# A change to a kernel

A Trainium2 kernel in raw Bass. Each change is traced through the code before it is run; then its result is given, and at the end why.

## The inputs

From the reference program:

~~~python
D_MODEL = 1024
BATCH = 1
SEQ = 512
DEPTH = 1
MEM_LEN = 256
HG_HEADS = 4
HG_KEY_DIM = 128
HG_VAL_DIM = 128
HG_KW = HG_HEADS * HG_KEY_DIM
HG_VW = HG_HEADS * HG_VAL_DIM
HG_CHUNK = 64
ATT_Q_HEADS = 8
ATT_KV_HEADS = 2
ATT_GROUP = ATT_Q_HEADS // ATT_KV_HEADS
ATT_HEAD_DIM = 64
ATT_QW = ATT_Q_HEADS * ATT_HEAD_DIM
ATT_KVW = ATT_KV_HEADS * ATT_HEAD_DIM
WINDOW = 128
ATT_BLOCK = 128
ROPE_THETA = 500000.0
ROT_DIM = ATT_HEAD_DIM // 4
MEM_HEADS = 4
MEM_HEAD_DIM = D_MODEL // MEM_HEADS
D_FF = 2816
CONV_WIDTH = 3
NORM_EPS = 1e-6
IN_SPLITS = (HG_KW, HG_KW, HG_KW, HG_VW, HG_VW, ATT_QW, ATT_KVW, ATT_KVW, D_MODEL, D_MODEL)
IN_COLS = sum(IN_SPLITS)
SPLIT_IDX = [int(c) for c in np.cumsum(IN_SPLITS)[:-1]]
CHUNK = 64
Q_BLOCK = 128
EPS = 1e-6
MLA_HEADS = 8
MLA_NOPE = 64
MLA_ROPE = 32
MLA_V = 64
MLA_Q_RANK = 384
MLA_KV_RANK = 256
ROPE_BASE = 10000.0
MLA_WIDTH = MLA_HEADS * MLA_V
DSA_HEADS = 8
DSA_HEAD_DIM = 64
DSA_WIDTH = DSA_HEADS * DSA_HEAD_DIM
def setup_inputs(seed=0):
    out = dict(first_inputs(seed))
    for name, value in second_inputs(seed + 1).items():
        if name != "x":
            out[name + "_2"] = value
    return out
def setup_inputs(seed=0):
    import zlib
    import numpy as np
    out = dict(_drawn_inputs(seed))
    spreads = {}
    factors = {'norm_mix': 4.625,
     'lower_bounds': 3.299,
     'hg_norm': 6.87,
     'attn_sink': 8.0,
     'norm_mem': 8.0,
     'norm_mem_kv': 8.0,
     'norm_ffn': 3.68,
     'conv_b': 8.0,
     'final_norm': 2.766,
     'norm_g_2': 4.432,
     'g_q_lat_2': 8.0,
     'g_kv_lat_2': 8.0}
    for name, (base, spread) in spreads.items():
        noise = np.random.default_rng([zlib.crc32(name.encode()), seed]).standard_normal(out[name].shape)
        drawn = base * np.exp(spread * noise) if base else spread * noise
        out[name] = __import__('jax').numpy.asarray(drawn.astype(out[name].dtype))
    for name, factor in factors.items():
        out[name] = (out[name] * factor).astype(out[name].dtype)
    return out
~~~

## The kernel

This version passes the check below. Parts that the changes do not touch are left out, as marked.

~~~python
from contextlib import ExitStack
import numpy as np
import concourse.bass as bass
from concourse import mybir
F32, F32R, I32 = mybir.dt.float32, mybir.dt.float32r, mybir.dt.int32
ACT = mybir.ActivationFunctionType
ALU = mybir.AluOpType
AX = mybir.AxisListType
P = 128
S = 512
ST = S // P
D = 1024
# ... lines 13 to 29 left out
RUN = 32
# ... lines 31 to 38 left out
IDXW_SCALE = IDX_HEADS ** -0.5
# ... lines 40 to 59 left out
MEM_ORDER = [("k", 0, 0), ("k", 0, 1), ("q", 0, 0), ("q", 0, 1)] + [m for step in MEM_STEPS for m in step]
# ... lines 61 to 75 left out
for _name, _need in STREAM:
    FIRST[_name] = len(ENDS)
    for _k in _need:
        _slots += _k
        ENDS.append(_slots)
FULL, REST = divmod(_slots, RAW)
SLOTS = (FULL + (REST > 0)) * RAW
def running(table):
    at, n = {}, 0
    for name, count in table:
        at[name] = n
        n += count
# ... lines 88 to 92 left out
SPLIT, _ = running([("mix", DC), ("rec", 4), ("att", 4), ("merged", DC), ("memory", DC), ("mem", DC),
                    ("mem_out", DC), ("ffn", DC), ("hidden", FC), ("mix2", DC), ("q_lat", 3),
                    ("c_kv", 2), ("y_a", 4), ("y_b", 4), ("merged2", DC)])
IN_BANKS = {SPLIT[n] + c for n in ("mix", "merged", "memory", "mem", "ffn", "hidden", "mix2", "q_lat", "merged2")
            for c in range({"hidden": FC, "q_lat": 3}.get(n, DC))}
NORMS = ["mix", "memory", "mem", "ffn", "final", "mix2", "q_lat", "c_kv", "out"]
CHUNKS = {n: {"q_lat": 3, "c_kv": 2}.get(n, DC) for n in NORMS}
SQUARE, _ = running([(n, CHUNKS[n]) for n in NORMS[1:]])
ADDED, _ = running([(n, CHUNKS[n] - 1) for n in NORMS[1:]])
TURNED, _ = running([(f"head{h}", 1) for h in range(HG_HEADS)] + [("v_a", 1)] + [(f"mem{h}", 2) for h in range(MEM_HEADS)]
                    + [("v_b", 4)])
SILU, _ = running([("q_r", 4), ("g_r", 4), ("z_a", 4), ("z_b", 4)])
HALF_DONE, _ = running([("rec_mix", DC // 2), ("att_mix", DC // 2), ("uq", 3), ("ukv_k", 3), ("ukv_v", 3),
                        ("a_mix", DC // 2), ("b_mix", DC // 2)])
ROTATE, _ = running([("first", 5), ("second", 3)])
# ... lines 108 to 110 left out
    return 0, i + 1
KINDS = {
    "window": dict(heads=[0, 4, 1, 5, 2, 6, 3, 7], keys=band, per_round=8, banks=1, out="att", group=2),
    "memory": dict(heads=list(range(MEM_HEADS)), keys=lambda i: (0, 2), per_round=4, banks=2, out="mem_out", group=1),
    "mla": dict(heads=list(range(8)), keys=causal, per_round=8, banks=1, out="y_a", group=2),
    "dsa": dict(heads=list(range(8)), keys=causal, per_round=8, banks=1, out="y_b", group=2),
}
KINDS["window"]["serves"] = [(1, slice(0, S)), (0, slice(0, 2 * P)), (2, slice(P, S)), (3, slice(2 * P, S))]
# ... lines 119 to 132 stand in the diff
    n = range(a // size, (b - 1) // size + 1)
    return [(items[i], max(a - size * i, 0), min(b - size * i, size)) for i in n]
VALUE_STEPS = [[("v_b", 0)], [("v_b", 1)], [("v_b", 2), ("v_b", 3)], [("v_b", 4), ("v_b", 5)], [("v_b", 6)], [("v_b", 7)]]
def dsa_pieces(s):
    if s < 8:
        return pieces(6 * s, 6 * s + 6, DSA_ITEMS[2:8], BLK)
    whole = [(item, 0, BLK) for item in VALUE_STEPS[s - 8]] if s < 14 else []
    return whole + (pieces(4 * (s - 12), 4 * (s - 11), DSA_ITEMS[16:18], BLK) if s >= 12 else [])
def dsa_done(s):
    return [item for item, a, b in dsa_pieces(s) if b == BLK]
def mix_pieces(s):
    out = []
    for n in range(16 + 72 * s // 16, 16 + 72 * (s + 1) // 16):
        p, w = divmod(n, 24)
        k, i = (4 * p + w // 8, w % 8) if w < 16 else (4 * p + 2 + (w - 16) // 4, w % 4)
        out.append((k, i))
# ... lines 149 to 153 left out
NORM_LAG = 1
# ... lines 155 to 165 left out
def build(nc, stream, xT, memT, pos, vecs, ident_d, const_r, const_a, const_d, sink_d, relb_d, gvec, x1_d, out_d):
    with ExitStack() as ctx:
# ... lines 168 to 174 left out
        def place(name, shape, dt=F32, at=None):
            size = 4 * int(np.prod(shape[1:]))
            off = aligned(size) if at is None else at
            assert off + size <= 229344, (name, off + size)
            if at is None:
                top[0] = off + size
            return nc.alloc_sbuf_tensor_at(name, shape, dt, offset=off)
# ... lines 182 to 189 left out
        ident = place("ident", [P, P])
# ... lines 191 to 194 left out
        sums0 = aligned()
        sums = place("sums", [P, S])
        std = place("std", [P, S])
        rstd0 = aligned()
        rstd = place("rstd", [P, S])
        nt0 = aligned()
        nt = place("nt", [P, 2, S])
# ... lines 202 to 208 stand in the diff
        ocol = place("ocol", [P, 16])
        tick = place("tick", [P, 2])
        warm = place("warm", [P, len(NORMS) + 2])
        g12 = place("g12", [P, DC])
        OVER = top[0] = aligned()
        cA = place("cA", [P, COLS_A])
        cR = place("cR", [P, COLS_R], F32R)
# ... lines 216 to 279 left out
        u0 = aligned()
# ... lines 281 to 283 left out
        uH = place("uH", [P, DC, S], F32R, at=u0)
        uL = place("uL", [P, 5, S], F32R, at=u0 + 4 * 8 * S)
        eps = place("eps", [P, P], at=u0 + 4 * 13 * S)
# ... lines 287 to 342 left out
        def bank(b):
            return pair[b // 2][:, S * (b % 2):S * (b % 2) + S]
# ... lines 345 to 391 left out
        a_sc, a_max, a_neg, a_exp, a_prob, a_turn, a_pt, a_pv = (
# ... lines 393 to 443 left out
        def _(pe):
            mm = nc.tensor.matmul
# ... lines 446 to 452 left out
            def norm_sum(name, width=S):
# ... lines 454 to 456 left out
                mm(bank(7)[:, :width], ones[:, :], sums[:, :width], start=True, stop=True).then_inc(sum_done, 1)
# ... lines 458 to 470 left out
            def weight(r, j):
                cs = slice(P * j, P * j + P)
# ... lines 473 to 475 left out
            def project_two(stage, xs, inputs):
                g = FIRST[stage]
                outs, slots = [open_bank(g), open_bank(g + 1)], []
                order = [(0, 0), (0, 1), (1, 0), (1, 1)] + [(n, k) for k in range(2, len(xs)) for n in range(2)]
# ... lines 480 to 501 left out
            def turn_chunk(stage, raw, at, k, tiles=ST):
                out_of_bank(pe, FIRST[stage] + raw)
                out = open_bank(FIRST[stage] + at)
                for t in range(tiles):
                    cs = slice(P * t, P * t + P)
# ... lines 507 to 527 left out
            def rotate(name, n, src, raw, perm, at=None, to=None):
# ... lines 529 to 536 left out
                mm(out, perm, src, start=True, stop=True).then_inc(rot_done, 1)
# ... lines 538 to 556 left out
            def token_scales(heads):
                for h in heads:
                    pe.wait_ge(o_diag, h + 1)
                    mm(bank((5, 6, 7, 4)[h]), ones[:, :], kk[:, 1, h, :], start=True, stop=True).then_inc(o_wide, 1)
            def recurrence(beside):
# ... lines 562 to 564 left out
                def turn_logs(h):
# ... lines 566 to 568 left out
                    for d in range(2):
                        for i in range(ST):
                            cs = slice(P * i, P * i + P)
# ... lines 572 to 589 left out
                def tile_decays(h, i):
# ... lines 591 to 594 left out
                    for d, name in enumerate(("Df", "Db")):
                        for x, low in ((lftH, False), (lftL, True)):
                            for g in range(2):
                                rows = slice(HALF * g, HALF * g + HALF)
                                last = mm(bank(2 + 2 * d + g)[:, :LQ], x[rows, d, i, :], c_r(name, 0, LQ)[rows, :],
                                          start=not low, stop=low)
                    last.then_inc(dec_done, 1)
                def tile_scores(h, i):
# ... lines 603 to 608 left out
                    for l in range(1, LEVELS):
                        xs = slice(P * (l - 1), P * l)
                        mm(pair[3][:, P * l:P * l + P], X[:, n % 2, 1, xs], X[:, n % 2, 0, xs], start=True, stop=True)
                    cs = slice(P * i, P * i + P)
                    if i == 0:
                        pe.wait_ge(k_made, h + 1)
                    mm(pair[3][:, :P], xk[:, cs], xq[:, cs], start=True, stop=True)
                    mm(pair[3][:, P * LEVELS:], kfb[:, cs], qT[:, h, cs], start=True, stop=True).then_inc(sc_done, 1)
                def cross_scores(h):
# ... lines 618 to 624 left out
                    for j in range(ST):
# ... lines 626 to 628 left out
                        mm(out[:, P * t:P * t + P], e[:, near_k[j]:near_k[j] + P], e[:, near_q[t]:near_q[t] + P], start=True, stop=True)
                        f = 2 if j < 2 else 0
                        at, step = far_q[f]
                        last = mm(out[:, P * f:P * f + 2 * P].rearrange("p (t k) -> p t k", t=2), e[:, far_k[j]:far_k[j] + P],
                                  e[:, at:at + 2 * step].rearrange("p (t k) -> p t k", t=2)[:, :, :P], start=True, stop=True)
                    last.then_inc(cross_done, 1)
                def output(h):
# ... lines 636 to 641 left out
                    for j in range(ST):
                        last = mm(bank(2), vr[:, j, P * h:P * h + P], Sg[:, j, :], start=j == 0, stop=j == ST - 1)
# ... lines 644 to 648 left out
                for n in range(2):
                    pe.wait_ge(spreads, n + 1)
                    mm(bank(6 + n), c_a("pick", 0, P), wide[:, n, :], start=True, stop=True).then_inc(widened, 1)
# ... lines 652 to 654 left out
                beside(0, 0)
                for h in range(HG_HEADS):
# ... lines 657 to 660 left out
                    beside(h, 1)
                    tile_decays(h, 2)
                    tile_scores(h, 1)
                    if more:
                        beside(h, 2)
# ... lines 666 to 673 left out
                    else:
                        beside(h, 3 if more else 2)
# ... lines 676 to 680 left out
                    if not more:
                        beside(h, 3)
                    if more:
                        tile_decays(h + 1, 0)
                    beside(h, 4)
                    if more:
                        beside(h + 1, 0)
                    output(h)
            def attention(name, terms, value, probs, turned, beside=lambda s: None, tail=lambda n: None):
                kind = KINDS[name]
                units, u0, n, group = kind["units"], kind["first"], len(kind["units"]), kind["group"]
# ... lines 692 to 719 stand in the diff
                    pe.wait_ge(a_pt, u0 + ST * (js[-1] + 1))
                    ahead = 2 if banks == 1 else 1
                    if ST * js[0] % per == 0 and rnd >= ahead:
                        pe.wait_ge(nt_made, k0 + banks * (rnd - ahead + 1))
                    for bk in range(banks):
                        out = bank(6 + (rnd % 2 if banks == 1 else bk))
                        for n_t, (t, qs) in enumerate(kind["serves"]):
                            for j in js:
                                w, rows = value(kind["heads"][j], t, bk)
# ... lines 729 to 746 stand in the diff
                g = FIRST[stage] + k
                if i == 0:
                    open_bank(g)
                    if half <= 0:
                        open_slot()
                r = (n_slot[0] - 1) % SPL
                x, n = (n_parts[i], DC) if gate else (branch[i], 4)
# ... lines 754 to 759 left out
            def project_part(stage, c, xs, a, b):
# ... lines 761 to 765 left out
                for k in range(a, b):
                    last = three(bank(g % 2), weight(r, k), xs[k], k == 0, k == len(xs) - 1)
                if b == len(xs):
                    last.then_inc(multiplied, 1)
            def head_rows(h):
                return slice(64 * (h % 2), 64 * (h % 2) + 64)
            n_parts = parts(nH, nL, DC)
            pe.wait_ge(ones_set, 2)
            for p in range(DC // 2):
                pe.wait_ge(mix_added, p + 1)
                for i in range(ST):
                    last = mm(bank(7)[:, i:i + 1], mix_sq[:, 2 * p, P * i:P * i + P], ones[:, 0:1],
# ... lines 778 to 781 left out
            for i in range(ST):
                last = mm(bank(6)[:, P * i:P * i + P], ocol[:, i:i + 1].broadcast_to([P, P]), ident[:, :], start=True, stop=True)
# ... lines 784 to 789 left out
            def head_beside(h, j):
# ... lines 791 to 794 left out
                elif h + 1 == HG_HEADS:
                    if j == 1:
                        project("k_a", 0, 1, n_parts)
                    if j < 2:
                        for c in (2 * j, 2 * j + 1):
                            rotate("first", c, qa[:, c, :], FIRST["q_a"] + c, c_a("perm", 0, P), q_turn(c))
                    elif j == 2:
                        project("v_a", 0, 1, n_parts)
                    elif j == 3:
                        turn_chunk("v_a", 0, 1, TURNED["v_a"])
                        rotate("first", 4, ka[:, :], FIRST["k_a"], c_a("perm", 0, P), FIRST["k_turn"])
# ... lines 806 to 818 left out
            def window_terms(h, i, keys):
                rows = slice(64 * (h // 4), 64 * (h // 4) + 64)
                return [(qa[rows, h % 4, P * i:P * i + P], ka[rows, keys])]
            def window_value(h, t, bk):
                rows = slice(64 * (h // 4), 64 * (h // 4) + 64)
# ... lines 824 to 829 left out
            attention("window", window_terms, window_value, wx, wPT, rec_beside,
# ... lines 831 to 834 left out
            norm_sum("memory", MEM)
# ... lines 836 to 845 left out
            pe.wait_ge(nl_made, SPLIT["memory"] + DC)
# ... lines 847 to 871 left out
            mm(bank(6), eps[:, :], sums[:, :], start=False, stop=True).then_inc(sum_done, 1)
            project("q_lat", 1, 2, u_parts)
            project("c_kv", 0, 2, u_parts)
            def relative_bias(a, b):
                rows = slice(0, REL_BUCKETS)
                mm(bank(7)[0:8, :b - a], relb[:, :], c_d("onehot", a, b)[rows, :], start=True, stop=True).then_inc(gv_done, 1)
# ... lines 878 to 886 left out
            for i in range(ST):
                cs = slice(P * i, P * i + P)
                last = nc.tensor.transpose(bank(4)[:, cs], pk[:, cs], ident[:, :])
            last.then_inc(rep_done, 1)
            mm(bank(2), c_d("rep_k", 0, P), pk[:, :], start=True, stop=True).then_inc(rep_done, 1)
            mm(bank(3), c_d("rep_r", 0, P), pk[:, :], start=True, stop=True).then_inc(rep_done, 1)
# ... lines 893 to 998 left out
        def _(act):
# ... lines 1000 to 1005 left out
            def product(stage, c):
                g = FIRST[stage] + c
                per = {"uq": 2, "ukv_k": 4, "ukv_v": 4}.get(stage)
                if per is not None and c % per < per - 1:
                    act.wait_ge(half_done, HALF_DONE[stage] + c // per * (per - 1) + c % per + 1)
# ... lines 1011 to 1013 left out
            def copy_out(stage, c, dst, cols=None, scale=1.0):
                b, free = product(stage, c)
                A(dst, b if cols is None else cols(b), ACT.Copy, scale=scale).then_inc(free, 1)
# ... lines 1017 to 1026 left out
            def deviation(name, width=S):
# ... lines 1028 to 1031 left out
                A(std[:, :width], bank(7)[:, :width], ACT.Sqrt, scale=1.0 / (P * CHUNKS[name]), bias=EPS).then_inc(std_made, 1)
# ... lines 1033 to 1046 left out
            def high(name, c, dst, width=S):
                k = SPLIT[name] + c
                act.wait_ge(nt_made, k + 1)
                A(dst, split_at(k, width), ACT.Copy).then_inc(nh_made, 1)
# ... lines 1051 to 1060 left out
            def head_out(h, j):
                stage = f"head{h}"
                if j < 2:
                    b, free = product(stage, j)
                    A(kk[:, j, h, :], b, ACT.Sigmoid).then_inc(free, 1)
# ... lines 1066 to 1074 left out
            def recurrence(beside):
# ... lines 1076 to 1079 left out
                def logs_high(h):
                    act.wait_ge(lf_turned, h + 1)
                    A(lftH[:, :, :, :].rearrange("p d t k -> p (d t k)"), pair[1][:, :], ACT.Copy).then_inc(lh_made, 1)
# ... lines 1083 to 1091 left out
                def cross_copies(h):
# ... lines 1093 to 1095 left out
                    for j in range(ST):
                        for a, b in ((0, P * j), (P * j + P, S)):
                            if b > a:
                                last = A(Sg[:, j, a:b], bank(2 + (j + 1) % ST)[:, a:b], ACT.Copy)
# ... lines 1100 to 1111 left out
                A(sinA[:, :], bank(6), ACT.Copy).then_inc(tables, 1)
# ... lines 1113 to 1115 left out
                beside(0, 0)
                for h in range(HG_HEADS):
# ... lines 1118 to 1120 left out
                    beside(h, 1)
# ... lines 1122 to 1125 left out
                    beside(h, 2)
# ... lines 1127 to 1129 left out
                    beside(h, 3)
                    if more:
                        decays(n + UNITS + 1, LQ)
                    beside(h, 4)
                    if more:
                        beside(h + 1, 0)
                    if not more:
                        act.wait_ge(o_sum, 1)
                        A(ocol[:, 0:4 * h], bank(3)[:, 0:4 * h], ACT.Sqrt, scale=1.0 / P, bias=EPS).then_inc(o_std, 1)
                    act.wait_ge(o_done, h + 1)
                    A(kk[:, 0, h, :], bank(2), ACT.Square).then_inc(o_sq, 1)
                    A(qT[:, h, :], bank(2), ACT.Copy).then_inc(o_out, 1)
            def last_deviation():
                act.wait_ge(o_sum, 2)
                A(ocol[:, 12:16], bank(4)[:, 0:4], ACT.Sqrt, scale=1.0 / P, bias=EPS).then_inc(o_std, 1)
            def attention(name, probs, turned, dst, sink=False, beside=lambda s: None, tail=lambda n: None):
                kind = KINDS[name]
                units, u0, n, group = kind["units"], kind["first"], len(kind["units"]), kind["group"]
                per, banks = kind["per_round"], kind["banks"]
                turn_lag, _, out_lag = kind["lags"]
# ... lines 1150 to 1160 stand in the diff
                    a, b = kind["keys"](i)
                    act.wait_ge(a_turn, u + 1)
# ... lines 1163 to 1182 stand in the diff
            def mix_out(stage, k, sg, before=None):
                if k % 4 < 2:
                    c, ring = 2 * (k // 4) + k % 4, sg.shape[1]
                    y = 4 * (c // 2) + 2 + c % 2
                    if c >= ring:
                        out_of_bank(act, FIRST[stage] + y - 2 * ring)
                    elif before is not None:
                        out_of_bank(act, FIRST[before] + y + 2 * (DC - ring))
                    bk, free = product(stage, k)
                    A(sg[:, c % ring, :], bk, ACT.Sigmoid).then_inc(free, 1)
            def merge(stage, sg, dst, name, before, beside=lambda p: None):
                for k in range(16):
                    mix_out(stage, k, sg, before)
                    if k % 4 == 1:
                        beside(k // 4)
# ... lines 1198 to 1205 left out
            act.dma_start(ident[:, :], ident_d).then_inc(ld_id, 16)
# ... lines 1207 to 1216 left out
            A(ocol[:, :ST], bank(7)[:, :ST], ACT.Sqrt, scale=1.0 / D, bias=EPS).then_inc(std_made, 1)
# ... lines 1218 to 1249 left out
            attention("window", wx, wPT, attH, sink=True,
                      beside=lambda s: [mix_out("rec_mix", k, sgA) for k in mix_done(s)])
            barrier()
            act.dma_start(memx[:, :, :], memT).then_inc(ld_mem, 16)
            merge("att_mix", sgA, mgH, "merged", "rec_mix",
                  lambda p: squares("memory", memx, lambda c: act.wait_ge(ld_mem, 16), MEM, (2 * p, 2 * p + 1)))
            deviation("memory", MEM)
            for c in range(DC):
                high("memory", c, mnH[:, c, :], MEM)
# ... lines 1259 to 1289 left out
            for c in range(DC):
                out_of_bank(act, FIRST["down"] + c)
                A(uH[:, c, :], hT[:, c, :], ACT.Copy, scale=g12[:, c:c + 1]).then_inc(uh_made, 1)
                for n, total in ((0, sums), (1, sums2)):
# ... lines 1294 to 1299 left out
                    A(sq[:, a % 2, :] if c else total[:, :], hT[:, c, :], ACT.Square,
                      scale=vcol("final_norm", c) if n else 1.0).then_inc(sq_made, 1)
# ... lines 1302 to 1304 left out
            A(std[:, :], bank(6), ACT.Sqrt, scale=1.0 / D, bias=EPS * EPS).then_inc(std_made, 1)
            act.wait_ge(r_made, NORMS.index("final") + 1)
            A(bank(2), sums2[:, :], ACT.Copy).then_inc(scale_out, 1)
            A(std[:, :], bank(7), ACT.Sqrt, scale=1.0 / D, bias=EPS).then_inc(std_made, 1)
# ... lines 1309 to 1320 left out
            A(wtok[:, :, :], bank(4).rearrange("p (t k) -> p t k", k=P)[:, :, 64:64 + IDX_HEADS], ACT.Copy,
              scale=IDXW_SCALE).then_inc(rep_out, 1)
            for n, (b, dst) in enumerate(((2, ki), (3, kp))):
                act.wait_ge(rep_done, 2 + n)
                A(dst[:, :], bank(b), ACT.Copy).then_inc(rep_out, 1)
            def index_relu(n):
                w = P * (n // 2 + 2)
                act.wait_ge(t_sc, n + 1)
                for half in range(2):
                    two = pair[1 + half][:, :].rearrange("p (b t) -> p b t", b=2)[:, :, :w]
                    A(two, two, ACT.Relu, scale=IDX_SCALE).then_inc(t_relu, 1)
            sigmoids("z_a", [1])
            act.wait_ge(gv_done, 1)
            A(gv[:, :S], bank(7)[0:8, :], ACT.Copy).then_inc(gv_out, 1)
# ... lines 1335 to 1337 left out
            A(gv[:, S:], bank(7)[0:8, :TOEP - S], ACT.Copy).then_inc(gv_out, 1)
# ... lines 1339 to 1386 left out
            A(ycol[:, :], bank(0)[:, :ST], ACT.Sqrt, scale=1.0 / D, bias=EPS).then_inc(std_made, 1)
            act.wait_ge(r_made, NORMS.index("out") + 1)
            for i in range(ST):
                act.wait_ge(y_turned, i + 1)
                A(yo[:, i, S:], bank(OUT_BANK[i][1]), ACT.Copy, scale=ycol[:, i:i + 1]).then_inc(y_right, 1)
        @block.vector
        def _(dve):
# ... lines 1394 to 1444 left out
            def silu(stage, chunks, dst, scale=None):
                for c in chunks:
                    dve.wait_ge(sg_made, SILU[stage] + c + 1)
                    b, free = product(stage, c)
                    sg = sgb[:, (SILU[stage] + c) % 2, :]
                    if scale is None:
                        V.tensor_tensor(dst[:, c, :], b, sg, ALU.mult).then_inc(free, 1)
                    else:
                        V.scalar_tensor_tensor(out=dst[:, c, :], in0=b, scalar=scale, in1=sg,
                                               op0=ALU.mult, op1=ALU.mult).then_inc(free, 1)
# ... lines 1455 to 1466 left out
            def residual(stage, name, chunks=range(DC), after=lambda c: None):
                for c in chunks:
                    b, free = product(stage, c)
                    V.tensor_tensor(hT[:, c, :], b, hT[:, c, :], ALU.add).then_inc(free, 1)
# ... lines 1471 to 1493 left out
            def recurrence():
# ... lines 1495 to 1499 left out
                def keys(h):
                    for d in range(2):
                        own(V.tensor_scalar(kk[:, d, h, :], kk[:, d, h, :], lb(2, d, h), lb(1, d, h), ALU.mult, ALU.add))
                    if h:
                        dve.wait_ge(sc_done, ST * h)
                    V.tensor_tensor(kfb[:, :], kk[:, 0, h, :], kk[:, 1, h, :], ALU.add).then_inc(k_made, 1)
# ... lines 1506 to 1527 left out
                def tile(h, i):
# ... lines 1529 to 1532 left out
                    cs = slice(P * i, P * i + P)
                    for l in range(1, LEVELS):
# ... lines 1535 to 1546 left out
                        xs = slice(P * (l - 1), P * l)
# ... lines 1548 to 1569 left out
                def queries(h):
                    dve.wait_ge(sg_made, SILU["q_r"] + h + 1)
                    b, free = product(f"head{h}", 2)
                    V.scalar_tensor_tensor(out=qT[:, h, :], in0=b, scalar=HG_SCALE, in1=sgb[:, h % 2, :],
                                           op0=ALU.mult, op1=ALU.mult).then_inc(free, 1)
# ... lines 1575 to 1590 left out
                def turn_queries(c):
                    rotate("first", c, qa[:, c, :], cosA[:, :], sinA[:, :], q_turn(c))
                for h in range(HG_HEADS):
# ... lines 1594 to 1617 left out
                    else:
                        rotate("first", 4, ka[:, :], cosA[:, :], sinA[:, :], FIRST["k_turn"])
            def token_diagonals(n, heads):
                dve.wait_ge(o_std, n)
                cols = slice(4 * heads[0], 4 * heads[-1] + 4)
                own(V.reciprocal(ocol[:, cols], ocol[:, cols]))
                for h in heads:
                    for i in range(ST):
                        last = V.tensor_scalar(kk[:, 1, h, P * i:P * i + P], ident[:, :], ocol[:, 4 * h + i:4 * h + i + 1], None,
# ... lines 1627 to 1640 left out
            def rotary_angles():
# ... lines 1642 to 1649 left out
                src = ang[:, None, :].broadcast_to([P, 2, RUN])
                for piece in (PI_A, PI_B, PI_C):
                    own(V.scalar_tensor_tensor(out=rest[:, :, :], in0=turn[:, :, :], scalar=-piece, in1=src,
                                               op0=ALU.mult, op1=ALU.add))
                    src = rest[:, :, :]
# ... lines 1655 to 1666 left out
                V.tensor_scalar(cosA[:, :], bank(7), vcol("still", 0), None, ALU.add).then_inc(tables, 1)
            def attention(name, x_buf, scale, mask, hi, lo, bias=None, sink=False, gate=None,
                          beside=lambda s: None, tail=lambda n: None):
                kind = KINDS[name]
                units, u0, n, group = kind["units"], kind["first"], len(kind["units"]), kind["group"]
                per, banks = kind["per_round"], kind["banks"]
                out_lag = kind["lags"][2]
# ... lines 1674 to 1684 stand in the diff
                        src, by = sx, 1.0
                    V.tensor_tensor_reduce(out=sx, in0=src, in1=mask(i), scale=by, scalar=LOWEST, op0=ALU.add,
                                           op1=ALU.max, accum_out=st[:, 0:1]).then_inc(a_max, 1)
                    dve.wait_ge(a_max, u + 1)
                    if sink:
                        V.tensor_scalar(st[:, 1:2], st[:, 0:1], sinks[:, h:h + 1], -1.0, ALU.max, ALU.mult).then_inc(a_neg, 1)
                    else:
                        V.tensor_scalar(st[:, 1:2], st[:, 0:1], -1.0, None, ALU.mult).then_inc(a_neg, 1)
# ... lines 1693 to 1699 stand in the diff
                        own(V.tensor_tensor(st[:, 4:5], st[:, 2:3], st[:, 3:4], ALU.add))
# ... lines 1701 to 1719 stand in the diff
                            out = open_split(kind["out"], c)
                            dve.wait_ge(a_pv, kind["first_head"] + (y + 1) // ST)
                            src = bank(6 + (rnd % 2 if banks == 1 else bk))
                            if gate is None:
# ... lines 1724 to 1731 stand in the diff
                p = c // 2
                out_of_bank(dve, FIRST[stage] + 4 * p + c % 2)
                g = FIRST[stage] + 4 * p + 2 + c % 2
                if c % 2:
                    dve.wait_ge(multiplied, ENDS[g])
                else:
                    dve.wait_ge(half_done, HALF_DONE[stage] + p + 1)
                use(c, bank(g % 2), sg[:, c % sg.shape[1], :], freed[g % 2])
            def first_branch(stage, c, sg, mt):
                mix_branch(stage, c, sg, lambda c, src, g, free:
                           V.tensor_tensor(mt[:, c, :], src, g, ALU.mult).then_inc(free, 1))
            def merge(stage, sg, mt, name, hi, lo, beside=lambda p: None):
                def use(c, src, g, free):
                    out = open_split(name, c)
                    V.tensor_tensor(bank(2 + c % 2), src, g, ALU.mult).then_inc(free, 1)
# ... lines 1747 to 1750 left out
                for p in range(DC // 2):
                    beside(p)
# ... lines 1753 to 1794 left out
            attention("window", wx, ATT_SCALE, band_mask, attH, attL, sink=True,
                      beside=lambda s: [first_branch("rec_mix", c, sgA, mtA) for c in branches_done(s)],
                      tail=lambda n: first_branch("rec_mix", 6 + n, sgA, mtA))
            barrier()
            def add_memory(p):
                for c in (2 * p, 2 * p + 1):
                    if c:
                        accumulate("memory", c, MEM)
            merge("att_mix", sgA, mtA, "merged", mgH, mgL, add_memory)
            inverse("memory", MEM)
# ... lines 1805 to 1812 left out
            norm("memory", memx, "norm_mem_kv", mnH, mnL, MEM,
# ... lines 1814 to 1820 left out
            def mem_query(h, b):
                bk, free = product("mem", MEM_ORDER.index(("q", h, b)))
                V.tensor_tensor(mq[:, 2 * h + b, :], bk, rstd[:, :], ALU.mult).then_inc(free, 1)
# ... lines 1824 to 1839 left out
            for j in range(FC):
                w = [vcol("conv_w", 3 * j + t) for t in range(3)]
                x, y = gpad[:, j % 2, :], cv[:, j % 2, :]
                b, free = product("up", 2 * j)
                V.tensor_tensor(x[:, 1:S + 1], b, rstd[:, :], ALU.mult).then_inc(free, 1)
# ... lines 1845 to 1853 left out
                b, free = product("up", 2 * j + 1)
                V.tensor_tensor(fu[:, j % 2, :], b, sgb[:, j % 2, :], ALU.mult).then_inc(free, 1)
# ... lines 1856 to 1867 left out
            for c in range(DC):
                if c >= 2:
                    add_squares(c - 1)
                b, free = product("down", c)
                V.tensor_tensor(hT[:, c, :], b, hT[:, c, :], ALU.add).then_inc(free, 1)
# ... lines 1873 to 1879 left out
            def scaled(stage, c, dst):
                b, free = product(stage, c)
                V.tensor_tensor(dst[:, c, :], b, sums2[:, :], ALU.mult).then_inc(free, 1)
# ... lines 1883 to 1976 left out
            attention("dsa", dx, ATT_SCALE, top_mask, ybH, ybL, gate=zb, bias=head_bias,
                      beside=lambda s: [first_branch("a_mix", c, sgD, mtD) for c in branches_done(s)],
# ... lines 1979 to 1982 left out
            for c in range(DC):
                b, free = product("out2", c)
                V.tensor_tensor(hT[:, c, :], b, hT[:, c, :], ALU.add).then_inc(free, 1)
# ... lines 1986 to 2069 left out
def weight_stream(a):
# ... lines 2071 to 2109 left out
    for h in range(HG_HEADS):
        cs = slice(P * h, P * h + P)
# ... lines 2112 to 2130 left out
    named.update(conv_w=conv, lower=lower, inv_freq=inv, still=still)
# ... lines 2132 to 2155 left out
~~~

## The check

Each version is built for the chip and then run in the instruction-level simulator with its race detector on. The run must end, and the outputs must be finite and agree with the reference within bounds. A version can fail by a data race, a semaphore race, a deadlock, NaN or inf, wrong values, a read of memory that it has not written, or a refusal by the build. The simulator fills memory that was never written with NaN and refuses most reads of bytes that still belong to an earlier tile.

## Change 1, to the kernel above

~~~diff
--- before.py
+++ after.py
@@ -119,14 +119,45 @@
 KINDS["memory"]["serves"] = [(0, slice(0, S)), (1, slice(0, S))]
 for _n in ("mla", "dsa"):
     KINDS[_n]["serves"] = [(t, slice(P * t, S)) for t in range(ST)]
+KINDS["window"]["order"] = [[0, 3], [1], [2]]
+KINDS["memory"]["order"] = [[i] for i in range(ST)]
+for _n in ("mla", "dsa"):
+    KINDS[_n]["order"] = [[0, 2], [1], [3]]
+def last_before(kind, x, same):
+    n = [y + 1 for y in range(x) if kind["batch"][y] != kind["batch"][x] and same[y] == same[x]]
+    return max(n, default=0)
+def lay_out(kind, first):
+    g, heads, keys = kind["group"], kind["heads"], kind["keys"]
+    for name in ("units", "place", "batch", "side", "row", "at", "batches", "shares", "ends_head"):
+        kind[name] = []
+    for j in range(0, len(heads), g):
+        share = 0
+        for tiles in kind["order"]:
+            b = len(kind["batches"])
+            kind["batches"].append([])
+            kind["shares"].append([ST * (j // g) + share + n for n in range(len(tiles))])
+            share += len(tiles)
+            at = 0
+            for i in tiles:
+                for w in range(g):
+                    kind["batches"][b].append(len(kind["units"]))
+                    kind["units"].append((heads[j + w], i))
+                    kind["place"].append(j + w)
+                    kind["batch"].append(b)
+                    kind["side"].append(w if g == 2 else b % 2)
+                    kind["row"].append((2 * b + w) % 4 if g == 2 else b % 4)
+                    kind["at"].append(P * at)
+                at += keys(i)[1] - keys(i)[0]
+            kind["ends_head"].append(share == ST)
+    n = range(len(kind["units"]))
+    kind["side_free"] = [last_before(kind, x, kind["side"]) for x in n]
+    kind["row_free"] = [last_before(kind, x, kind["row"]) for x in n]
+    kind["first"], kind["first_head"] = first, first // ST
+    kind["lags"] = (3, 5, 7) if g == 1 else (1, 2, 3)
+    return first + len(kind["units"])
 _u = 0
 for _k in KINDS.values():
-    _g = _k["group"]
-    _k["units"] = [(_k["heads"][j + w], i) for j in range(0, len(_k["heads"]), _g) for i in range(ST) for w in range(_g)]
-    _k["place"] = [j + w for j in range(0, len(_k["heads"]), _g) for i in range(ST) for w in range(_g)]
-    _k["first"], _k["first_head"] = _u, _u // ST
-    _u += len(_k["units"])
-    _k["lags"] = (3, 5, 7) if _g == 1 else (1, 2, 3)
+    _u = lay_out(_k, _u)
 DSA_ITEMS = [("q_b", c) for c in range(4)] + [("k_b", c) for c in range(4)] + [("v_b", j) for j in range(8)] + [
     ("z_b", c) for c in range(4)]
 def pieces(a, b, items, size):
@@ -202,7 +233,7 @@
         sgb0 = aligned()
         sgb = place("sgb", [P, 2, S])
         vraw = place("vraw", [P, 2, S])
-        stat = place("stat", [P, 4, 8])
+        stat = place("stat", [P, 8, 8])
         lbs = place("lbs", [P, 64])
         sinks = place("sinks", [P, 8])
         ycol = place("ycol", [P, ST])
@@ -692,28 +723,31 @@
                 per, banks, k0 = kind["per_round"], kind["banks"], SPLIT[kind["out"]]
                 turn_lag, pv_lag, _ = kind["lags"]
                 def scores(s):
-                    xs = range(group * s, group * s + group)
-                    if xs[-1] >= 2:
-                        pe.wait_ge(a_max, u0 + xs[-1] - 1)
-                    tiles = []
-                    for x in xs:
-                        a, b = kind["keys"](units[x][1])
-                        tiles.append((bank(2 + (u0 + x) % 2)[:, :P * (b - a)], terms(*units[x], slice(P * a, P * b))))
-                    count = len(tiles[0][1])
-                    for t in range(count):
-                        for out, pairs in tiles:
-                            last = mm(out, *pairs[t], start=t == 0, stop=t == count - 1)
-                            if t == count - 1:
-                                last.then_inc(a_sc, 1)
+                    xs = kind["batches"][s]
+                    free = kind["side_free"][xs[-1]]
+                    if free:
+                        pe.wait_ge(a_max, u0 + free)
+                    for n_x in range(0, len(xs), group):
+                        tiles = []
+                        for x in xs[n_x:n_x + group]:
+                            a, b = kind["keys"](units[x][1])
+                            at = kind["at"][x]
+                            tiles.append((bank(2 + kind["side"][x])[:, at:at + P * (b - a)], terms(*units[x], slice(P * a, P * b))))
+                        count = len(tiles[0][1])
+                        for t in range(count):
+                            for out, pairs in tiles:
+                                last = mm(out, *pairs[t], start=t == 0, stop=t == count - 1)
+                                if t == count - 1:
+                                    last.then_inc(a_sc, 1)
                 def turn_probs(x):
                     (h, i), u = units[x], u0 + x
                     a, b = kind["keys"](i)
                     pe.wait_ge(a_prob, u + 1)
-                    if x >= 2:
-                        pe.wait_ge(a_pt, u - 1)
+                    if kind["side_free"][x]:
+                        pe.wait_ge(a_pt, u0 + kind["side_free"][x])
                     for t in range(b - a):
-                        cs = slice(P * t, P * t + P)
-                        last = nc.tensor.transpose(bank(4 + u % 2)[:, cs], probs[:, u % 4, cs], ident[:, :])
+                        cs = slice(kind["at"][x] + P * t, kind["at"][x] + P * t + P)
+                        last = nc.tensor.transpose(bank(4 + kind["side"][x])[:, cs], probs[:, kind["row"][x], cs], ident[:, :])
                     last.then_inc(a_turn, 1)
                 def weigh(js):
                     rnd = ST * js[0] // per
@@ -729,18 +763,18 @@
                                 last = mm(out[rows, qs], w, turned[:, j % 2, t, qs], start=n_t == 0,
                                           stop=n_t == len(kind["serves"]) - 1)
                     last.then_inc(a_pv, len(js))
-                steps = n // group
+                steps = len(kind["batches"])
                 for s in range(steps + pv_lag):
                     if s < steps:
                         scores(s)
-                        beside(s)
+                        for n_b in kind["shares"][s]:
+                            beside(n_b)
                     else:
                         tail(s - steps)
-                    y = group * (s - pv_lag) + group - 1
-                    if y >= 0 and units[y][1] == ST - 1:
-                        weigh(kind["place"][y + 1 - group:y + 1])
+                    if s >= pv_lag and kind["ends_head"][s - pv_lag]:
+                        weigh([kind["place"][x] for x in kind["batches"][s - pv_lag][-group:]])
                     if 0 <= s - turn_lag < steps:
-                        for x in range(group * (s - turn_lag), group * (s - turn_lag) + group):
+                        for x in kind["batches"][s - turn_lag]:
                             turn_probs(x)
             def mix_part(stage, k, branch, i):
                 gate, half = k % 4 < 2, k % 4 - 2
@@ -1150,11 +1184,11 @@
                 def exponents(x):
                     (h, i), u = units[x], u0 + x
                     a, b = kind["keys"](i)
-                    st = stat[:, u % 4, :]
+                    st = stat[:, u % 8, :]
                     act.wait_ge(a_neg, u + 1)
                     if sink:
                         A(st[:, 3:4], sinks[:, h:h + 1], ACT.Exp, bias=st[:, 1:2])
-                    px = probs[:, u % 4, :P * (b - a)]
+                    px = probs[:, kind["row"][x], kind["at"][x]:kind["at"][x] + P * (b - a)]
                     A(px, px, ACT.Exp, bias=st[:, 1:2], accum_out=st[:, 2:3]).then_inc(a_exp, 1)
                 def turned_probs(x):
                     (h, i), u, j = units[x], u0 + x, kind["place"][x]
@@ -1163,20 +1197,22 @@
                     if i == 0 and j >= 2:
                         act.wait_ge(a_pv, kind["first_head"] + j - j % group - (2 - group))
                     A(turned[:, j % 2, a:b, P * i:P * i + P],
-                      bank(4 + u % 2)[:, :P * (b - a)].rearrange("p (t q) -> p t q", q=P), ACT.Copy).then_inc(a_pt, 1)
-                steps = n // group
+                      bank(4 + kind["side"][x])[:, kind["at"][x]:kind["at"][x] + P * (b - a)].rearrange("p (t q) -> p t q", q=P),
+                      ACT.Copy).then_inc(a_pt, 1)
+                steps = len(kind["batches"])
                 for s in range(steps + out_lag + 2):
                     if s < steps:
-                        for x in range(group * s, group * s + group):
+                        for x in kind["batches"][s]:
                             exponents(x)
-                        beside(s)
+                        for n_b in kind["shares"][s]:
+                            beside(n_b)
                     elif s < steps + 2:
                         tail(s - steps)
                     if 0 <= s - turn_lag < steps:
-                        for x in range(group * (s - turn_lag), group * (s - turn_lag) + group):
+                        for x in kind["batches"][s - turn_lag]:
                             turned_probs(x)
-                    y = group * (s - out_lag - 1) + group - 1
-                    if 0 <= y < n and y % per == per - 1:
+                    if 0 <= s - out_lag - 1 < steps and kind["ends_head"][s - out_lag - 1]:
+                        y = kind["batches"][s - out_lag - 1][-1]
                         for bk in range(banks):
                             c = (y // per) * banks + bk
                             high(kind["out"], c, dst[:, c, :])
@@ -1674,11 +1710,11 @@
                 def row_max(x):
                     (h, i), u = units[x], u0 + x
                     a, b = kind["keys"](i)
-                    w, st = P * (b - a), stat[:, u % 4, :]
+                    cs, st = slice(kind["at"][x], kind["at"][x] + P * (b - a)), stat[:, u % 8, :]
                     dve.wait_ge(a_sc, u + 1)
-                    if x >= 4:
-                        dve.wait_ge(a_turn, u - 3)
-                    sx, src, by = x_buf[:, u % 4, :w], bank(2 + u % 2)[:, :w], scale
+                    if kind["row_free"][x]:
+                        dve.wait_ge(a_turn, u0 + kind["row_free"][x])
+                    sx, src, by = x_buf[:, kind["row"][x], cs], bank(2 + kind["side"][x])[:, cs], scale
                     if bias is not None:
                         own(V.scalar_tensor_tensor(out=sx, in0=src, scalar=scale, in1=bias(h, i),
                                                    op0=ALU.mult, op1=ALU.add))
@@ -1693,7 +1729,7 @@
                 def normalise(x):
                     (h, i), u = units[x], u0 + x
                     a, b = kind["keys"](i)
-                    px, st = x_buf[:, u % 4, :P * (b - a)], stat[:, u % 4, :]
+                    px, st = x_buf[:, kind["row"][x], kind["at"][x]:kind["at"][x] + P * (b - a)], stat[:, u % 8, :]
                     dve.wait_ge(a_exp, u + 1)
                     total = st[:, 2:3]
                     if sink:
@@ -1701,19 +1737,20 @@
                         total = st[:, 4:5]
                     own(V.reciprocal(st[:, 5:6], total))
                     V.tensor_scalar(px, px, st[:, 5:6], None, ALU.mult).then_inc(a_prob, 1)
-                steps = n // group
+                steps = len(kind["batches"])
                 for s in range(steps + out_lag + 3):
                     if 0 <= s - NORM_LAG < steps:
-                        for x in range(group * (s - NORM_LAG), group * (s - NORM_LAG) + group):
+                        for x in kind["batches"][s - NORM_LAG]:
                             normalise(x)
                     if s < steps:
-                        for x in range(group * s, group * s + group):
+                        for x in kind["batches"][s]:
                             row_max(x)
-                        beside(s)
+                        for n_b in kind["shares"][s]:
+                            beside(n_b)
                     elif s < steps + 2:
                         tail(s - steps)
-                    y = group * (s - out_lag) + group - 1
-                    if 0 <= y < n and y % per == per - 1:
+                    if 0 <= s - out_lag < steps and kind["ends_head"][s - out_lag]:
+                        y = kind["batches"][s - out_lag][-1]
                         rnd = y // per
                         for bk in range(banks):
                             c = rnd * banks + bk
@@ -1724,8 +1761,8 @@
                                 V.tensor_copy(out, src).then_inc(nt_made, 1)
                             else:
                                 V.tensor_tensor(out, src, gate[:, c, :], ALU.mult).then_inc(nt_made, 1)
-                    y = group * (s - out_lag - 2) + group - 1
-                    if 0 <= y < n and y % per == per - 1:
+                    if 0 <= s - out_lag - 2 < steps and kind["ends_head"][s - out_lag - 2]:
+                        y = kind["batches"][s - out_lag - 2][-1]
                         for bk in range(banks):
                             low(kind["out"], (y // per) * banks + bk, hi, lo)
             def mix_branch(stage, c, sg, use):
~~~

### Trace

1. The diff, hunk by hunk.
 - `KINDS`: adds `order`, `last_before` and `lay_out`. Units are now grouped in batches, with `side`, `row`, `at`, `side_free`, `row_free`, `shares` and `ends_head`.
 - `stat`: 4 rows become 8.
 - PE `scores`: banks 2 and 3 by `side`, columns by `at`, waits on `a_max`, increments `a_sc`.
 - PE `turn_probs`: banks 4 and 5 by `side`, reads `probs` by `row`, waits on `a_pt`, increments `a_turn`.
 - PE, ACT and DVE step loops: steps are batches, and `beside` runs once per share.
 - ACT `exponents` and `turned_probs`: new row, columns and bank.
 - DVE `row_max` and `normalise`: new row and columns, `stat` index `u % 8`.

2. Layout for "mla" (group 2, order `[[0, 2], [1], [3]]`, causal keys 1, 3, 2, 4). Batch 0 holds x = 0, 1 (tile 0, `at` 0) and x = 2, 3 (tile 2, `at` 128). Tile 2 takes columns 128:512, which ends exactly at the end of the 512-column bank. Batch 1 holds x = 4, 5 and batch 2 holds x = 6, 7; `ends_head` is False, False, True. For "window", taking `band` at no more than two key tiles, batch 0 ends at most at column 512. All units of a head pair still number 8, so `u0 + ST * (js[-1] + 1)` in `weigh` stays the pair's last unit count.

3. "memory" (group 1): `side = b % 2`, `row = b % 4`, one unit per batch. For x = 5, `side_free` is 4, so the wait is `u0 + 4`, equal to the old `u - 1`. `row_free` is 2, equal to the old `u - 3`. This kind is unchanged in effect.

4. Can the softmax statistics be overwritten? Row `u % 8` returns after eight units, which is three batches for group 2. Batch b is normalised at DVE step b+1, and `row_max` of batch b+3 comes at step b+3 on the same engine, after `dve.wait_ge(a_exp, u + 1)` of the old unit. The row is free. The larger `stat` adds 128 bytes; the total cannot be formed.

5. Can a `probs` row be overwritten? `row = (2*b + w) % 4`, so batches b and b+2 share rows. For x = 6 (batch 2, w 0), row 0 was last held by x = 0 and 2, so `row_free` is 3 and `dve.wait_ge(a_turn, u0 + 3)` covers both transposes. Units of one batch in one row have disjoint columns. That access is ordered in SBUF. The allocations of `wx` and its siblings are in left-out lines, so whether the window row holds tile 3's columns past 256 cannot be read here.

6. Could the loops deadlock? PE step s runs `scores(s)` after `a_max` of batch s-1, then the besides, then turns batch s-1. DVE `row_max` of batch s needs turns of batch s-2, which PE issued at step s-1. ACT exponents of batch s need only `a_neg` from that `row_max`. PE turns of batch s-1 need `a_pt` of batch s-2, produced at ACT step s-1. No cycle appears. In the last trips for 12 batches, `weigh` runs at s = 13 within `range(14)`, DVE's `low` at s = 16 within `range(18)`, and ACT's `high` at s = 15 within `range(17)`.

7. Do the besides remain complete? Shares run 0,1 / 2 / 3 / 4,5 and so on up to 15, in the same sequence on all three engines, after the score work of a step. Each engine sees the old sixteen calls. A beside can wait for another engine's earlier share, which that engine reaches after row maxima or exponents already supplied by `scores(s)`. The printed lines show no cycle; bodies left out cannot be checked.

8. Is the `turned` buffer safe? Tile 0 leads each pair, so `if i == 0 and j >= 2` still meets the `a_pv` wait before any write for the new pair. For j = 2 it asks for `first_head + 2`, given by `weigh` at PE step 4, before `turn_probs` of batch 3. The order closes this.

9. The score banks within one batch. The PE waits once, at the top: `pe.wait_ge(a_max, u0 + free)`. In window batch 0, `free` is 0 and there is no wait. It issues x = 0 to bank 2, columns 0:128, and increments `a_sc`; x = 1 to bank 3; then x = 2 to bank 2 from column 128. DVE's `row_max(0)` waits `dve.wait_ge(a_sc, u + 1)`, that is `u0 + 1`, and reads bank 2 columns 0:128 over all partitions. What orders that read against the x = 2 matmul writing bank 2? `last_before` excludes units with equal `batch`, and no later PE wait stands between x = 0 and x = 2. Nothing orders them.

10. Do disjoint columns make it harmless? The Trainium skill's PSUM page says a TensorE write and a VectorE read of one bank and quadrant at once raise a collision, whether they touch the same bytes or disjoint columns. Both accesses span all four quadrants. The removed code gave consecutive units alternate banks, and its wait for `xs[-1] - 1` had the previous pair's maxima done before either bank was rewritten. So the old form never had this pair open. The x = 2 matmul follows x = 1 directly, so the overlap is likely in time, not just permitted.

11. The transposed banks show the same shape. `turn_probs(0)` writes bank 4 and increments `a_turn`. ACT's `turned_probs` waits on the turn count and reads bank 4 columns 0:128. The PE then transposes x = 2 into bank 4 once `a_prob` reaches `u0 + 3`. With `side_free` 0 there, and in later batches naming only an earlier batch, no `a_pt` wait covers x = 0. A second unordered pair of engines meets on one bank, in "window", "mla" and "dsa" alike.

12. Does the second matmul's `start=True` hurt the first result? The PSUM page says it clears bits and not data, and x = 0's accumulation is finished before x = 2 opens. The values stay intact apart from the conflict.

13. Weighing. Semaphore counts, rows, statistics and loop ends close. The unseen width of `wx` remains an open allocation risk and carries no finding. The first fault on the printed path is the unordered PE write and DVE read of bank 2 in the first two-tile window batch, repeated on bank 4 with ACT. The forecast is a PSUM bank conflict reported as a data race. The doubt is whether the detector judges disjoint columns by bank.

Verdict before the run: it fails with a data race (chance of passing: 27 in 100).

### Result

The version failed with a data race.

~~~text
PsumBankConflict: PSUM bank conflict (core 0): DVE READ(pair1) and the earlier PE WRITE(pair1) both use PSUM bank 2, partitions 0-31, and nothing orders them: the earlier instruction is PE instruction #1174 and engine DVE is only synchronized with PE instructions through #1172.
Prior Instruction I-1718 :  PE Matmult out=[dt.float32@pair1_set+256:[[1024, 128], [1, 256]]] in=[dt.float32@ka_80_set+256:[[512, 64], [1, 256]], dt.float32@qa_79_set+384:[[2048, 64], [1, 128]]] start_tensor_calc=True stop_tensor_calc=True tile_size=(64, 128) tile_position=(0, 0)  update:S[a_sc]++1
Current Instruction I-10196 : DVE TENSOR_TENSOR_REDUCE_ADD_MAX wait:S[a_sc]>=1 out=[dt.float32@wx_102_set:[[2048, 128], [1, 256]], dt.float32@stat_65_set:[[64, 128], [1, 1]]] in=[dt.float32@pair1_set:[[1024, 128], [1, 256]], dt.float32@cA_73_set+1280:[[2176, 128], [1, 256]], -340000000000000000000000000000000000000, 0.125] isa_opcode=174 verify=True op_name=TENSOR_TENSOR_REDUCE_ADD_MAX rd1_en=True subdim=0 shape=CustomDveShape.TTSS imm2=0.0 row=1 perf_max=0 stateful=False 
~~~

## Trying a fix

Steps 9 and 10 found it: PE #1174 is window x = 2, while DVE's `a_sc` >= 1 covers only #1172, x = 0. Readers must wait for their batch's last unit; step 11's `a_turn` wait needs the same. Adding PE waits inside `scores` would also serve, but would split the batch.

~~~diff
--- before.py
+++ after.py
@@ -1194,5 +1194,5 @@
                     (h, i), u, j = units[x], u0 + x, kind["place"][x]
                     a, b = kind["keys"](i)
-                    act.wait_ge(a_turn, u + 1)
+                    act.wait_ge(a_turn, u0 + kind["batches"][kind["batch"][x]][-1] + 1)
                     if i == 0 and j >= 2:
                         act.wait_ge(a_pv, kind["first_head"] + j - j % group - (2 - group))
@@ -1712,5 +1712,5 @@
                     a, b = kind["keys"](i)
                     cs, st = slice(kind["at"][x], kind["at"][x] + P * (b - a)), stat[:, u % 8, :]
-                    dve.wait_ge(a_sc, u + 1)
+                    dve.wait_ge(a_sc, u0 + kind["batches"][kind["batch"][x]][-1] + 1)
                     if kind["row_free"][x]:
                         dve.wait_ge(a_turn, u0 + kind["row_free"][x])
~~~

Each reader now starts after every PE write of its batch, and the next batch's PE writes still wait on `a_max` or `a_pt`. PE issues a whole batch without needing that batch's readers, so no cycle appears. The message's row step of 2048 confirms four `wx` rows of 512 columns. The left-out besides, masks and value functions, now met in another tile order, may still hide a second fault. Chance of passing: 82 in 100.

The patched version passed the check.

The run confirms the repair under the check; the patched version was not run on a chip. It cures the fault but adds more order than needed: x = 0 also waits for x = 3 on the other side, and in one-tile batches each unit waits for its partner. So it is too strict that readers must wait for their batch's last unit: the batch's last unit on the reader's own side is enough. PE waits inside `scores` would order only banks 2 and 3; banks 4 and 5 would need waits in `turn_probs`. The patched version's wait gives up, within a batch, the overlap of a read with the other bank's writes. The batching stays. The `a_turn` hunk was not tested alone, so its need is not proven by a run.

## Why change 1 failed

The deciding rule comes from the PSUM page, and the message applies it: engines must be ordered by bank and quadrant, not by columns. In the passing kernel, alternate banks and the waits for `u0 + xs[-1] - 1` on `a_max` and `u - 1` on `a_pt` kept both pairs of accesses ordered.

On a chip. The race could do harm too if the two accesses overlap in time (not run): the PSUM page measures TensorE-write against VectorE-read collisions even at disjoint columns, with an error and mostly wrong reads.

The trace in hindsight. The forecast was right. Steps 9 and 10 decided it, with the pair of engines, the bank and the missing wait.

Step 9 is false in "columns 0:128" and "x = 2 to bank 2 from column 128": the window read covers columns 0:256, and x = 2 writes from column 256, 256 wide. Step 11's "columns 0:128" for ACT holds for "mla" and "dsa", while the window's tile 0 takes 0:256.

The result settles the doubt of step 13: the detector judges by bank. The printed `wx` row pitch, 2048 over four rows, gives 512 columns and settles step 5. Step 7 rested on left-out beside bodies, and the patched version's pass bears it out. Step 11's second fault was never reported; the patched version closes it with the `a_turn` wait for the batch's last unit.

To carry over. When a change packs several units into one PSUM bank, check that each read by another engine is ordered against every write of that batch to the same bank and quadrant, even at disjoint columns. Either the reader waits for the batch's last write to its bank, or the writer waits for the read before it writes there again.
